# A change to a kernel

A Trainium2 kernel in raw Bass. Each change is traced through the code before it is run; then its result is given, and at the end why.

## The inputs

From the reference program:

~~~python
D_MODEL = 1024
BATCH = 1
SEQ = 512
DEPTH = 2
N_MIXERS = 2
N_SUB = 3
D_FF = 2816
MLSTM_HEADS = 8
MLSTM_DQK = D_MODEL // (2 * MLSTM_HEADS)
MLSTM_DV = D_MODEL // MLSTM_HEADS
MLSTM_CHUNK = 64
CONV_WIDTH = 4
MLSTM_QK_COLS = 2 * MLSTM_HEADS * MLSTM_DQK
MLSTM_V_COLS = MLSTM_HEADS * MLSTM_DV
MLSTM_PROJ = MLSTM_QK_COLS + 2 * MLSTM_V_COLS + 2 * MLSTM_HEADS
DIL_GROUPS = ((128, 1), (512, 4), (2048, 16))
N_GROUPS = len(DIL_GROUPS)
ATTN_HEADS = 8
ATTN_HEAD_DIM = D_MODEL // ATTN_HEADS
ATTN_PROJ = N_GROUPS * 3 * ATTN_HEADS * ATTN_HEAD_DIM
ALPHA = (2 * DEPTH) ** 0.25
BETA = (8 * DEPTH) ** -0.25
LN_EPS = 1e-5
RMS_EPS = 1e-6
N_MLSTM_LAYERS = (DEPTH + 1) // 2
N_ATTN_LAYERS = DEPTH // 2
kernel_name = 'hybrid_mlstm_dilated_attn_macaron_deepnorm_adaln'
_drawn_inputs = setup_inputs
def setup_inputs(seed: int = 0) -> dict:
    key = jax.random.key(seed)
    ks = jax.random.split(key, 20)
    na, nb_ = N_MLSTM_LAYERS, N_ATTN_LAYERS
    x = jax.random.normal(ks[0], (BATCH, SEQ, D_MODEL), jnp.float32)
    c = jax.random.normal(ks[1], (BATCH, D_MODEL), jnp.float32)
    ada_w = _dense(ks[2], D_MODEL, (DEPTH, D_MODEL, N_SUB * 3 * D_MODEL), 0.1)
    ada_b = 0.01 * jax.random.normal(ks[3], (DEPTH, N_SUB * 3 * D_MODEL), jnp.float32)
    ln_g = 1.0 + 0.02 * jax.random.normal(ks[4], (DEPTH, N_SUB, D_MODEL), jnp.float32)
    ln_b = 0.02 * jax.random.normal(ks[5], (DEPTH, N_SUB, D_MODEL), jnp.float32)
    ffn_w_in = _dense(ks[6], D_MODEL, (DEPTH, 2, D_MODEL, 2 * D_FF))
    ffn_w_out = _dense(ks[7], D_FF, (DEPTH, 2, D_FF, D_MODEL), BETA)
    mlstm_w_in = jnp.concatenate([
        _dense(ks[8], D_MODEL, (na, D_MODEL, MLSTM_QK_COLS)),
        _dense(ks[9], D_MODEL, (na, D_MODEL, MLSTM_V_COLS), BETA),
        _dense(ks[10], D_MODEL, (na, D_MODEL, MLSTM_V_COLS + 2 * MLSTM_HEADS)),
    ], axis=-1)
    mlstm_gate_bias = jnp.concatenate([
        0.1 * jax.random.normal(ks[11], (na, MLSTM_HEADS), jnp.float32),
        3.0 + 3.0 * jax.random.uniform(ks[12], (na, MLSTM_HEADS), jnp.float32),
    ], axis=-1)
    mlstm_conv_w = _dense(ks[13], CONV_WIDTH, (na, CONV_WIDTH, MLSTM_QK_COLS))
    mlstm_head_gain = 1.0 + 0.02 * jax.random.normal(ks[14], (na, MLSTM_V_COLS), jnp.float32)
    mlstm_w_out = _dense(ks[15], MLSTM_V_COLS, (na, MLSTM_V_COLS, D_MODEL), BETA)
    qkv_scale = jnp.array([1.0, 1.0, BETA], jnp.float32)[:, None]
    attn_w_in = (_dense(ks[16], D_MODEL, (nb_, D_MODEL, N_GROUPS, 3, ATTN_HEADS * ATTN_HEAD_DIM)) * qkv_scale
                 ).reshape(nb_, D_MODEL, ATTN_PROJ)
    attn_w_out = _dense(ks[17], ATTN_HEADS * ATTN_HEAD_DIM, (nb_, ATTN_HEADS * ATTN_HEAD_DIM, D_MODEL), BETA)
    return {'x': x, 'c': c, 'ada_w': ada_w, 'ada_b': ada_b, 'ln_g': ln_g, 'ln_b': ln_b,
            'ffn_w_in': ffn_w_in, 'ffn_w_out': ffn_w_out, 'mlstm_w_in': mlstm_w_in,
            'mlstm_gate_bias': mlstm_gate_bias, 'mlstm_conv_w': mlstm_conv_w,
            'mlstm_head_gain': mlstm_head_gain, 'mlstm_w_out': mlstm_w_out,
            'attn_w_in': attn_w_in, 'attn_w_out': attn_w_out}
def setup_inputs(seed=0):
    import zlib
    import numpy as np
    out = dict(_drawn_inputs(seed))
    spreads = {}
    factors = {'ada_b': 5.34, 'mlstm_head_gain': 8.0}
    for name, (base, spread) in spreads.items():
        noise = np.random.default_rng([zlib.crc32(name.encode()), seed]).standard_normal(out[name].shape)
        drawn = base * np.exp(spread * noise) if base else spread * noise
        out[name] = __import__('jax').numpy.asarray(drawn.astype(out[name].dtype))
    for name, factor in factors.items():
        out[name] = (out[name] * factor).astype(out[name].dtype)
    return out
~~~

## The kernel

This version passes the check below. Parts that the changes do not touch are left out, as marked.

~~~python
import math
from contextlib import ExitStack
import concourse.bass as bass
from concourse import mybir
F32 = mybir.dt.float32
F32R = mybir.dt.float32r
ALU = mybir.AluOpType
ACT = mybir.ActivationFunctionType
AX = mybir.AxisListType
P = 128
D_MODEL = 1024
SEQ = 512
D_FF = 2816
DEPTH = 2
N_SUB = 3
NLAYERS = DEPTH * N_SUB
HEADS = 8
DQK = 64
KD = D_MODEL // P
NF = D_FF // P
# ... lines 21 to 28 left out
DIL = 4
SCALE = P ** -0.5
MASKED = -1e30
RING = 4
ATT_RING = 3
K_CHUNKS = [(0, 8), (8, 8), (16, 6)]
FFN_UNITS = 2 * NF + len(K_CHUNKS) * KD
MLSTM_UNITS = 4 * KD
HEAD_UNITS = [(0, 0), (0, 1), (1, 0), (1, 1), (2, 0), (2, 1), (0, 2), (1, 2), (2, 2)]
ATT_HEAD_UNITS = len(HEAD_UNITS) * HEADS
FIRST = [0]
for _size in (FFN_UNITS, MLSTM_UNITS, FFN_UNITS, FFN_UNITS, ATT_HEAD_UNITS + KD, FFN_UNITS):
    FIRST.append(FIRST[-1] + _size)
N_UNITS = FIRST[-1]
ATT0, ATT1 = FIRST[4], FIRST[4] + ATT_HEAD_UNITS
# ... lines 44 to 49 stand in the diff
G1_COL, G2_COL = 7 * P, 11 * P
SEG = [0, 512, 896, 1152, 1280]
class Pos:
    def __init__(self, first, step=0, i=None):
        self.first, self.step, self.i = first, step, i
    def __add__(self, n):
        return Pos(self.first + n, self.step, self.i)
    def __sub__(self, n):
        return self + -n
    def __mul__(self, n):
        return Pos(self.first * n, self.step * n, self.i)
    def __floordiv__(self, n):
        assert self.step % n == 0
        return Pos(self.first // n, self.step // n, self.i)
    def __mod__(self, n):
        assert self.step % n == 0
        return self.first % n
    @property
    def at(self):
        return self.i * self.step + self.first if self.step else self.first
def at(first, step, i):
    return Pos(first, step, i) if i is not None else Pos(first)
def pos(x):
    return x if isinstance(x, Pos) else Pos(x)
def wait(eng, sem, count):
    count = pos(count)
    if count.step:
        assert count.first > 0, "a wait in a loop must be for a positive count"
    elif count.first <= 0:
        return
    eng.wait_ge(sem, count.at)
def one(index):
    return bass.ds(pos(index).at, 1)
def slot_of(u):
    u = pos(u)
    return (u - ATT0) % ATT_RING if ATT0 <= u.first < ATT1 else u % RING
def fill_of(u):
    u = pos(u)
    if u.first < ATT0:
        return u // RING + 1
    if u.first < ATT1:
        return (u - ATT0) // ATT_RING + (ATT0 // RING + 1)
    extra = ATT_HEAD_UNITS // ATT_RING if (u - ATT1) % RING < ATT_RING else 0
    return (u - ATT1) // RING + (ATT0 // RING + extra + 1)
def units_before(u):
    u = pos(u)
    if ATT0 + ATT_RING <= u.first < ATT1 + ATT_RING:
        return u - (ATT_RING - 1)
    if u.first == ATT1 + ATT_RING:
        return pos(0)
    return u - (RING - 1)
def trunk(nc, x, c, ada_w, ada_b, ln_g, ln_b, ffn_w_in, ffn_w_out, mlstm_w_in, mlstm_gate_bias,
          mlstm_conv_w, mlstm_head_gain, mlstm_w_out, attn_w_in, attn_w_out, out):
    stack = ExitStack()
    with stack:
        def keep(ctx, name, shape, dt=F32):
            return ctx.enter_context(nc.sbuf_tensor(name, shape, dt))
        def sb(name, shape, dt=F32):
            return keep(stack, name, shape, dt)
        def sem(name):
            return stack.enter_context(nc.semaphore(name))
        xres = sb("xres", [P, KD, SEQ])
        xh = sb("xh", [P, KD, SEQ], F32R)
        xl = sb("xl", [P, KD, SEQ], F32R)
        w_raw = sb("w_raw", [P, RING, KD, P])
        w_hi = sb("w_hi", [P, RING, KD, P], F32R)
        w_lo = sb("w_lo", [P, RING, KD, P], F32R)
        ada_t = sb("ada_t", [P, ADA_RING, CHUNK])
        ada_acc = sb("ada_acc", [P, CHUNK])
        ident = sb("ident", [P, P])
        ones = sb("ones", [P, P])
        cols = sb("cols", [P, 3, P])
        mod = sb("mod", [P, NLAYERS * 3 * KD])
        gate_c = sb("gate_c", [P, NLAYERS * KD])
        mul_c = sb("mul_c", [P, NLAYERS * KD])
        add_c = sb("add_c", [P, NLAYERS * KD])
        cond = sb("cond", [P, KD])
# ... lines 127 to 132 left out
        sq = sb("sq", [P, SEQ])
        st = sb("st", [P, 2, 5, 2])
        with ExitStack() as r:
            duo = keep(r, "duo", [P, 2, SEQ])
        acc = sb("acc", [P, 2, SEQ])
# ... lines 138 to 143 stand in the diff
        with ExitStack() as r:
            sig = keep(r, "sig", [P, HEADS, SEQ])
            qk = keep(r, "qk", [P, KD, SEQ])
            vtok = keep(r, "vtok", [P, NB, D_MODEL])
            with ExitStack() as rr:
# ... lines 149 to 182 left out
        ln_t = acc[:, :, 0:HALF]
        ln_m = ada_acc[:, :].rearrange("p (j q) -> p j q", q=HALF)
        psum = stack.enter_context(nc.psum_tensor("psum", [P, 8, SEQ], F32))
        def y_of(h):
            return yv[:, h, :] if h < 2 else qk[:, h // 2 - 1 + (HEADS // 2) * (h % 2), :]
        decay_d = nc.dram_tensor("decay_d", [HEADS, SEG[NB] + SEQ], F32, kind="Internal").ap()
        joint_d = nc.dram_tensor("joint_d", [2, SEQ], F32, kind="Internal").ap()
        share_d = nc.dram_tensor("share_d", [SEQ], F32, kind="Internal").ap()
        s_rows, s_xtok, s_gb = sem("rows_in"), sem("xtok_in"), sem("gate_bias_in")
        s_const, s_mask, s_tok = sem("consts_made"), sem("mask_steps"), sem("start_values")
        s_colsT, s_cols, s_cond = sem("cols_transposed"), sem("cols_made"), sem("cond_made")
# ... lines 194 to 199 stand in the diff
        s_sg, s_gu, s_hh, s_hl = sem("silu_gate"), sem("hidden"), sem("hidden_high"), sem("hidden_ready")
        s_z, s_sq, s_acc1, s_acc2 = sem("z_tiles"), sem("z_squares"), sem("z_sums"), sem("zz_sums")
        s_tail = sem("first_half_tiles")
        s_stat, s_mom, s_sd, s_rstd, s_bc = (sem("ln_sums"), sem("ln_moment_steps"), sem("ln_sd"),
                                             sem("ln_rstd"), sem("ln_rows_spread"))
# ... lines 205 to 229 left out
        s_fT, s_fo, s_fo2, s_out = (sem("out_transposed"), sem("out_by_act"), sem("out_by_dve"),
                                    sem("out_stored"))
        ffn_index = {0: 0, 2: 1, 3: 2, 5: 3}
        START = 2
        EV_START = 4
# ... lines 235 to 241 stand in the diff
            return 2 + 4 * n
        def tail(n):
            return 1 if n in ffn_index else 2
        def d0(n):
            return KD - tail(n)
# ... lines 247 to 258 left out
        def cols_of(half):
            return slice(half * HALF, (half + 1) * HALF)
        def tail_units(n):
            return 3 if n in ffn_index else 2
        def lead_limit(n):
            return ATT0 + ATT_RING if n == 3 else min(FIRST[n + 1] + RING, N_UNITS)
# ... lines 265 to 270 left out
        def unit_source(u):
            u = pos(u)
            n = max(k for k in range(NLAYERS) if FIRST[k] <= u.first)
            m = u - FIRST[n]
            if n in ffn_index:
                l, j = n // N_SUB, (n % N_SUB) // 2
                if m.first < 2 * NF:
                    col = (m // 2) * P + (m % 2) * D_FF
                    return w_in_v[l][j][:, :, bass.ds(col.at, P)]
                m = m - 2 * NF
                k0, kt = K_CHUNKS[m % 3]
                return w_out_v[l][j][:, k0:k0 + kt, bass.ds(((m // 3) * P).at, P)]
            if n == 1:
                part = m.first // KD
                col = (m - part * KD) * P + (0, V_COL, O_COL, 0)[part]
                return (ml_in_v, ml_in_v, ml_in_v, ml_out_v)[part][:, :, bass.ds(col.at, P)]
            if m.first >= ATT_HEAD_UNITS:
# ... lines 288 to 291 left out
        def ada_share(c0, d):
            if d == 0:
                return c0 + NF // 2, range(KD)
            return c0 + NF // 2 + 1 + (d - 1) // 3, (range(0, 3), range(3, 6), range(6, 8))[(d - 1) % 3]
        block = stack.enter_context(nc.Block())
        @block.sync
        def _(sp):
            def load_unit(u):
                wait(sp, s_lo, units_before(u))
                src = unit_source(u)
                sp.dma_start(w_raw[:, slot_of(u), 0:src.shape[1], :], src).then_inc(s_raw[slot_of(u)], 16)
            def load_ada(ch, ks=range(KD)):
# ... lines 304 to 326 stand in the diff
                    for j in range(4):
                        load_unit(Pos(u0 + 4 + j + start, step, i))
                    if with_ada:
                        load_ada(Pos(c0 + start // 4, step // 4, i))
                with_ada = ada_rounds(n) > 0
                r = min(ada_rounds(n) or NF, NF // 2 - 1)
                with sp.Fori(0, r) as i:
                    in_round(i, 0, 4)
                with_ada = ada_rounds(n) == NF // 2
                if r < NF // 2 - 1:
                    with sp.Fori(0, NF // 2 - 1 - r) as i:
                        in_round(i, 4 * r, 4)
                in_round(None, 4 * (NF // 2 - 1), 0)
                o0 = u0 + 2 * NF
                for d in range(KD):
# ... lines 342 to 344 left out
                    if n == 0 and d < d0(n):
                        load_ada(*ada_share(c0, d))
# ... lines 347 to 350 left out
            def attention():
# ... lines 352 to 354 left out
                with sp.Fori(0, HEADS - 1) as i:
# ... lines 356 to 365 left out
            for b in range(NB):
                sp.wait_ge(s_fo, b + 1)
                sp.wait_ge(s_fo2, b + 1)
                sp.dma_start(out[0, b * P:(b + 1) * P, :], xtok[:, b, :]).then_inc(s_out, 16)
            sp.wait_ge(s_out, 16 * NB)
        @block.gpsimd
        def _(pool):
            for w in range(2):
                nc.gpsimd.dma_start(gbias[:, w:w + 1], mlstm_gate_bias[0, w * HEADS:(w + 1) * HEADS].unsqueeze(1)
                                    ).then_inc(s_gb, 16)
            nc.gpsimd.memset(ident[:, :], 0.0).then_inc(s_const, 1)
            nc.gpsimd.memset(ones[:, :], 1.0).then_inc(s_const, 1)
# ... lines 378 to 380 left out
            nc.gpsimd.affine_select(out=ident[:, :], in_=ident[:, :], compare_op=ALU.not_equal, fill=1.0,
# ... lines 382 to 386 left out
            def z_sums(n):
                tiles = [(d, slice(0, SEQ), d) for d in range(d0(n))]
                for half in range(2):
                    tiles += [(d0(n) + i, cols_of(half), d0(n) + tail(n) * half + i) for i in range(tail(n) - 1)]
                for a, (d, c, k) in enumerate(tiles):
                    pool.wait_ge(s_z, z_before(n) + k + 1)
                    pool.wait_ge(s_acc1, acc_before(n) + a + 1)
                    nc.gpsimd.tensor_tensor(acc[:, 0, c], acc[:, 0, c], xres[:, d, c], ALU.add).then_inc(s_acc1, 1)
                    pool.wait_ge(s_sq, sq_before(n) + k + 1)
                    pool.wait_ge(s_acc2, acc_before(n) + a + 1)
                    nc.gpsimd.tensor_tensor(acc[:, 1, c], acc[:, 1, c], sq[:, c], ALU.add).then_inc(s_acc2, 1)
# ... lines 398 to 441 left out
        def _(act):
            def high(u):
# ... lines 444 to 446 left out
                nc.scalar.activation(w_hi[:, s], w_raw[:, s], ACT.Copy).then_inc(s_hi, 1)
            def square(n, d):
                wait(act, s_z, d + (z_before(n) + 1))
                wait(act, s_acc2, d + (acc_before(n) + 1))
                nc.scalar.activation(sq[:, :], xres[:, one(d), :], ACT.Square).then_inc(s_sq, 1)
# ... lines 452 to 461 left out
            def high_x(n, half, d, src):
                nc.scalar.activation(xh[:, d, cols_of(half)], src, ACT.Identity,
                                     bias=add_c[:, d + n * KD:d + n * KD + 1],
                                     scale=mul_c[:, d + n * KD:d + n * KD + 1]).then_inc(s_xhi, 1)
            def ln_tiles(n, half, ds):
                for d in ds:
                    src = ln_t[:, d % 2, :]
# ... lines 469 to 471 left out
                    nc.scalar.activation(xres[:, d, cols_of(half)], src, ACT.Identity,
                                         bias=cols[:, 0, 48 + n * KD + d:49 + n * KD + d],
                                         scale=cols[:, 0, n * KD + d:n * KD + d + 1]).then_inc(s_xnew, 1)
# ... lines 475 to 490 left out
            def ffn(n):
                u0, h0 = FIRST[n], NF * ffn_index[n]
                act.wait_ge(s_xnew, xnew_before(n))
                with act.Fori(0, NF // 2) as i:
                    for j in range(2):
# ... lines 496 to 502 left out
                        nc.scalar.activation(hh[:, one(f), :], duo[:, j:j + 1, :], ACT.Copy).then_inc(s_hh, 1)
# ... lines 504 to 512 left out
            def gates():
# ... lines 514 to 518 left out
                nc.scalar.activation(grow[:, 2, :], grow[:, 2, :], ACT.Ln, bias=ones[0:HEADS, 0:1]).then_inc(s_ga, 1)
                act.wait_ge(s_gr, 7)
                nc.scalar.activation(decay[:, SEG[NB]:], grow[:, 5, :], ACT.Exp, scale=-1.0).then_inc(s_ga, 1)
            def mlstm():
                n, u0, e0 = 1, FIRST[1], ev_before(1)
                act.wait_ge(s_xnew, xnew_before(n))
                act.wait_ge(s_gin, 32)
                nc.scalar.activation(g_hi[:, :, :], g_raw[:, :, :], ACT.Copy).then_inc(s_ghi, 1)
                for half in range(2):
                    for j in range(4):
# ... lines 529 to 531 left out
                        nc.scalar.activation(duo[:, j % 2, :], psum[:, j, :], ACT.Copy).then_inc(s_ev, 1)
# ... lines 533 to 537 left out
                with act.Fori(0, 2) as i:
                    for j in range(4):
# ... lines 540 to 542 left out
                        nc.scalar.activation(duo[:, j % 2, :], psum[:, j, :], ACT.Copy).then_inc(s_ev, 1)
                        high(m + (u0 + 4))
                def gate_out(h):
                    act.wait_ge(s_unit, u0 + 2 * KD + h + 1)
                    nc.scalar.activation(sig[:, h, :], psum[:, 6, :], ACT.Copy).then_inc(s_ev, 1)
# ... lines 548 to 583 left out
                for h in range(HEADS):
                    act.wait_ge(s_y2, h + 1)
                    nc.scalar.activation(xh[:, h, :], y_of(h), ACT.Copy).then_inc(s_yh, 1)
# ... lines 587 to 592 left out
            def attention():
                n, e0 = 4, ev_before(4)
                act.wait_ge(s_xnew, xnew_before(n))
                def head(t, prev):
                    for j in range(9):
# ... lines 598 to 600 left out
                        src = psum[:, j % 3, :]
                        if g:
                            src = src.rearrange("p (i r) -> p r i", r=DIL)
                        if which < 2:
                            if which == 0 and g == 0:
                                wait(act, s_as, t)
                            dst = (qT, kT)[which][:, g, :]
                        else:
                            wait(act, s_vt, t * 3 + (START + KD + g - 1))
                            dst = duo[:, g % 2, :]
                        if g:
                            dst = dst.rearrange("p (r i) -> p r i", r=DIL)
                        nc.scalar.activation(dst, src, ACT.Copy).then_inc(s_ev, 1)
# ... lines 614 to 644 left out
                def prob_out(t):
                    wait(act, s_pt, t + 1)
                    for bank in (3, 5):
                        b0 = (bank - 3) * 4
                        nc.scalar.activation(probT[:, b0:b0 + 4, :].rearrange("p b q -> p (b q)"),
                                             psum[:, bank, :], ACT.Copy).then_inc(s_pta, 1)
                def out_copy(t):
                    wait(act, s_o, t + 1)
                    nc.scalar.activation(yn[:, :], psum[:, 7, :], ACT.Copy).then_inc(s_on, 1)
                def out_high(t):
                    wait(act, s_oe, t + 1)
                    nc.scalar.activation(yh[:, one(t), :], yn[:, :].unsqueeze(1), ACT.Copy).then_inc(s_yh, 1)
# ... lines 657 to 662 left out
                token_exps(t)
                prob_out(t)
                out_copy(t)
                out_high(t)
                for d in range(d0(n)):
# ... lines 668 to 675 stand in the diff
            for half in range(2):
                for d in range(KD):
                    act.wait_ge(s_xnew, d + 1)
                    high_x(0, half, d, xres[:, d, cols_of(half)])
            ffn(0)
# ... lines 681 to 685 left out
            for b in range(NB):
                act.wait_ge(s_fT, 2 * b + 1)
                nc.scalar.activation(xtok[:, b, 0:SEQ], psum[:, 2 * b, :], ACT.Copy).then_inc(s_fo, 1)
        @block.vector
        def _(dve):
            def low(u):
                s = slot_of(u)
                wait(dve, s_hi, pos(u) + 1)
                nc.vector.tensor_tensor(w_lo[:, s], w_raw[:, s], w_hi[:, s].bitcast(F32),
                                        ALU.subtract).then_inc(s_lo, 1)
            def ada(ch, ks=range(KD)):
# ... lines 697 to 703 stand in the diff
                                                ALU.mult).then_inc(s_ada, 1)
                    else:
                        wait(dve, s_ada, ch * KD + k)
                        nc.vector.scalar_tensor_tensor(out=ada_acc[:, :], in0=ada_t[:, s, :],
                                                       scalar=cond[:, k:k + 1], in1=ada_acc[:, :],
                                                       op0=ALU.mult, op1=ALU.add).then_inc(s_ada, 1)
            def mod_column(ch):
                ch = pos(ch)
                l = ch.first // CHUNKS
                wait(dve, s_modp, ch + 1)
                nc.vector.tensor_tensor(mod[:, bass.ds((ch * 4).at, 4)], psum[:, 7, 0:4],
                                        cols[:, 1 + l, bass.ds(((ch - l * CHUNKS) * 4).at, 4)],
                                        ALU.add).then_inc(s_mod, 1)
            def derive(n, weight):
                c0, d0 = 3 * KD * n, der_before(n)
                wait(dve, s_mod, min((c0 + 5 * KD) // 4, 2 * CHUNKS))
                nc.vector.tensor_scalar(gate_c[:, n * KD:(n + 1) * KD], mod[:, c0 + 2 * KD:c0 + 3 * KD], 1.0,
                                        weight / ALPHA, ALU.add, ALU.mult).then_inc(s_der, 1)
# ... lines 722 to 724 left out
                nc.vector.scalar_tensor_tensor(out=mul_c[:, k1:k1 + KD], in0=mod[:, c1 + KD:c1 + 2 * KD],
                                               scalar=1.0, in1=cols[:, 0, n * KD:(n + 1) * KD],
                                               op0=ALU.add, op1=ALU.mult).then_inc(s_der, 1)
                nc.vector.scalar_tensor_tensor(out=add_c[:, k1:k1 + KD], in0=mod[:, c1 + KD:c1 + 2 * KD],
                                               scalar=1.0, in1=cols[:, 0, 48 + n * KD:48 + (n + 1) * KD],
                                               op0=ALU.add, op1=ALU.mult).then_inc(s_der, 1)
                dve.wait_ge(s_der, d0 + 3)
                nc.vector.tensor_tensor(add_c[:, k1:k1 + KD], add_c[:, k1:k1 + KD], mod[:, c1:c1 + KD],
                                        ALU.add).then_inc(s_der, 1)
            def clear_sums(n):
                dve.wait_ge(s_der, der_before(n) + 1)
                nc.vector.memset(acc[:, 0, :], 0.0).then_inc(s_acc1, 1)
                nc.vector.memset(acc[:, 1, :], 0.0).then_inc(s_acc2, 1)
            def z_tile(n, d, bank, unit):
                dve.wait_ge(s_unit, unit + 1)
                dve.wait_ge(s_xnew, xnew_before(n))
                nc.vector.scalar_tensor_tensor(out=xres[:, d, :], in0=psum[:, bank, :],
                                               scalar=gate_c[:, n * KD + d:n * KD + d + 1], in1=xres[:, d, :],
                                               op0=ALU.mult, op1=ALU.add).then_inc(s_z, 1)
            def z_tail(n, half, unit):
                c = cols_of(half)
                for i in range(tail(n)):
# ... lines 747 to 751 left out
                    nc.vector.scalar_tensor_tensor(out=xres[:, d, c], in0=psum[:, tail_bank(n, half, i), c],
                                                   scalar=gate_c[:, n * KD + d:n * KD + d + 1], in1=xres[:, d, c],
                                                   op0=ALU.mult, op1=ALU.add).then_inc(s_z, 1)
            def ln_moments(n, half):
                k = 3 * (2 * n + half)
                dve.wait_ge(s_stat, 2 * n + half + 1)
                nc.vector.tensor_scalar(st[:, half, 0, :], psum[:, 6 + half, 0:2], -1 / D_MODEL, None, ALU.mult
                                        ).then_inc(s_mom, 1)
                dve.wait_ge(s_mom, k + 1)
                nc.vector.tensor_tensor(st[:, half, 1, :], st[:, half, 0, :], st[:, half, 0, :], ALU.mult
                                        ).then_inc(s_mom, 1)
                dve.wait_ge(s_mom, k + 2)
                nc.vector.scalar_tensor_tensor(out=st[:, half, 2, :], in0=psum[:, 6 + half, 2:4], scalar=1 / D_MODEL,
                                               in1=st[:, half, 1, :], op0=ALU.mult, op1=ALU.subtract
# ... lines 766 to 769 left out
            def low_x(n, half, d, src):
                k = 2 * KD * n + KD * half + d + 1
                nc.vector.tensor_scalar(ln_m[:, d % 2, :], src, mul_c[:, d + n * KD:d + n * KD + 1],
                                        add_c[:, d + n * KD:d + n * KD + 1], ALU.mult, ALU.add).then_inc(s_xm, 1)
# ... lines 774 to 777 left out
            def ln_tiles(n, half, ds):
                k = 2 * KD * n + KD * half
                for a in ds[::2]:
                    for d in (a, a + 1):
                        if n + 1 < NLAYERS:
                            dve.wait_ge(s_xhi, 2 * KD + k + d - 1)
                        dve.wait_ge(s_xnew, KD + k + d - 1)
                        dve.wait_ge(s_bc, 2 * n + half + 1)
                        nc.vector.tensor_tensor(ln_t[:, d % 2, :], psum[:, 6 + half, 0:HALF], xres[:, d, cols_of(half)],
                                                ALU.add).then_inc(s_t, 1)
                    for d in (a, a + 1):
                        dve.wait_ge(s_t, k + d + 1)
                        nc.vector.tensor_tensor(ln_t[:, d % 2, :], ln_t[:, d % 2, :], psum[:, 6 + half, HALF:],
                                                ALU.mult).then_inc(s_tn, 1)
# ... lines 792 to 795 left out
            def layer_norm(n):
# ... lines 797 to 799 left out
                if n == 0:
                    mod_column(ada_chunks(n) + NF // 2 + 2)
                ln_moments(n, 0)
                if tail_units(n) == 3 and lead:
                    low(lead.pop(0))
                ln_inverse(n, 0)
                ln_tiles(n, 0, (0, 1))
                if lead:
                    low(lead.pop(0))
                z_tail(n, 1, last)
                ln_tiles(n, 0, (2, 3))
                if lead:
                    low(lead.pop(0))
# ... lines 813 to 816 left out
            def ffn(n):
                u0, h0, c0 = FIRST[n], NF * ffn_index[n], ada_chunks(n)
                dve.wait_ge(s_x, 2 * (n + 1) * KD)
                def in_round(i, start, with_ada):
                    for j in range(2):
# ... lines 822 to 825 left out
                        nc.vector.tensor_tensor(duo[:, j, :], duo[:, j, :], psum[:, 2 * j + 1, :],
                                                ALU.mult).then_inc(s_gu, 1)
                        low(u + 4)
# ... lines 829 to 860 left out
            def gates():
                steps = [0]
                def step(ins):
# ... lines 864 to 866 left out
                dve.wait_ge(s_gb, 32)
# ... lines 868 to 892 left out
            def mlstm():
# ... lines 894 to 898 left out
                for half in range(2):
                    for j in range(4):
# ... lines 901 to 904 left out
                        nc.vector.tensor_scalar(conv[:, s, :], duo[:, s, :], tap(3), None, ALU.mult).then_inc(s_cx, 1)
# ... lines 906 to 926 left out
                def weigh(h):
                    dve.wait_ge(s_S, h + 1)
                    dve.wait_ge(s_dm, 4 * (h + 1))
                    for bank, lo, hi in ((0, SEG[0], SEG[1]), (1, SEG[1], SEG[2]), (2, SEG[2], SEG[4])):
                        nc.vector.scalar_tensor_tensor(out=dmat[:, h % 2, lo:hi], in0=psum[:, bank, 0:hi - lo],
                                                       scalar=DQK ** -0.5, in1=dmat[:, h % 2, lo:hi],
                                                       op0=ALU.mult, op1=ALU.mult).then_inc(s_SD, 1)
# ... lines 934 to 937 left out
                for h in range(HEADS):
# ... lines 939 to 948 left out
                    nc.vector.scalar_tensor_tensor(out=den[:, s, :], in0=psum[:, 7, :], scalar=1 / P,
                                                   in1=den[:, s, :], op0=ALU.mult, op1=ALU.add).then_inc(s_tt, 1)
# ... lines 951 to 953 left out
                    nc.vector.tensor_tensor(y_of(h), psum[:, 3 + s, :], den[:, s, :], ALU.mult).then_inc(s_y1, 1)
                def gate(h):
                    dve.wait_ge(s_y1, h + 1)
                    dve.wait_ge(s_og, h + 1)
                    nc.vector.scalar_tensor_tensor(out=y_of(h), in0=y_of(h), scalar=cols[:, 0, 104 + h:105 + h],
                                                   in1=sig[:, h, :], op0=ALU.mult, op1=ALU.mult).then_inc(s_y2, 1)
# ... lines 960 to 973 left out
            def attention():
                n = 4
                dve.wait_ge(s_x, 2 * (n + 1) * KD)
                def head(t, prev):
                    for j in range(9):
                        m = t * 9 + j
                        low(m + (ATT0 + ATT_RING))
# ... lines 981 to 1004 left out
                def mask_scores(t):
                    wait(dve, s_as, t + 1)
                    own = lambda n_b: mask[:, 1:2, :].broadcast_to([P, n_b, P])
                    def masked(lo, n_b, bank, col, m):
                        nc.vector.tensor_tensor(prob[:, lo:lo + n_b, :],
                                                psum[:, bank, col * P:(col + n_b) * P].rearrange(
                                                    "p (b q) -> p b q", q=P), m, ALU.add).then_inc(s_am, 1)
# ... lines 1012 to 1024 left out
                    nc.vector.tensor_scalar(nb[:, :, :], mx[:, :, :], -SCALE, None, ALU.mult).then_inc(s_nb, 1)
                def class_stats(t):
# ... lines 1027 to 1033 left out
                    for g in range(2):
                        nc.vector.tensor_tensor(pd[:, g, :], pe12[:, g, :], dn[:, 1 + g, :], ALU.mult
                                                ).then_inc(s_pc, 1)
                    wait(dve, s_pc, t * 6 + 5)
                    nc.vector.tensor_tensor(pm[:, 1, :], pd[:, 0, :], pd[:, 1, :], ALU.add).then_inc(s_pc, 1)
                def token_stats(t):
# ... lines 1040 to 1045 left out
                    nc.vector.tensor_tensor(nd[:, 0, :], dn[:, 0, :], ne[:, 0, :], ALU.mult).then_inc(s_nc, 1)
                    nc.vector.tensor_tensor(nd[:, 1, :], nm[:, 1, :], ne[:, 1, :], ALU.mult).then_inc(s_nc, 1)
                    wait(dve, s_nc, t * 8 + 5)
                    nc.vector.tensor_tensor(nd[:, 0, :], nd[:, 0, :], nd[:, 1, :], ALU.add).then_inc(s_nc, 1)
# ... lines 1050 to 1052 left out
                    nc.vector.tensor_tensor(f12[:, :], ne[:, 1, :], nd[:, 1, :], ALU.mult).then_inc(s_nc, 1)
                    nc.vector.tensor_tensor(fac[:, 0, :], ne[:, 0, :], nd[:, 1, :], ALU.mult).then_inc(s_fac, 1)
                def scale_prob(t):
                    wait(dve, s_nld, t * 16 + 16)
                    for g in range(2):
                        nc.vector.tensor_tensor(fac[:, 1 + g, :], pe12[:, g, :], pf[:, :], ALU.mult
                                                ).then_inc(s_fac, 1)
                    wait(dve, s_fac, t * 3 + 3)
                    def scaled(blk, f, shape):
                        nc.vector.tensor_tensor(blk, blk, f.unsqueeze(2).broadcast_to(shape), ALU.mult
# ... lines 1063 to 1071 left out
                def out_join(t):
                    wait(dve, s_on, t + 1)
                    y = yn[:, :].rearrange("p (i r) -> p i r", r=DIL)
                    nc.vector.tensor_tensor(y, y, psum[:, 3, :].rearrange("p (r i) -> p i r", r=DIL), ALU.add
# ... lines 1076 to 1087 left out
                low(ATT1 + ATT_RING)
# ... lines 1089 to 1093 left out
                out_low(t)
                for d in range(d0(n)):
                    low(ATT1 + 4 + d)
                    z_tile(n, d, d, ATT1 + d)
                layer_norm(n)
            for k, (s, count) in enumerate(((s_z, START), (s_gu, START), (s_hl, START), (s_ev, EV_START), (s_cf, START),
                             (s_vt, START), (s_vc, START), (s_qk, START))):
                nc.vector.memset(token[:, k:k + 1], 0.0).then_inc(s, count)
            dve.wait_ge(s_colsT, 1)
            nc.vector.tensor_copy(cols[:, 0, 0:112], psum[:, 4, 0:112]).then_inc(s_tok, 1)
            nc.vector.tensor_copy(cols[:, 1, 0:104], psum[:, 4, P:P + 104]).then_inc(s_tok, 1)
            nc.vector.tensor_copy(cols[:, 2, 0:72], psum[:, 4, 2 * P:2 * P + 72]).then_inc(s_cols, 1)
            dve.wait_ge(s_const, 7)
            nc.vector.tensor_reduce(sel4[:, :], ident[:, :].rearrange("p (a b) -> p b a", b=DIL), AX.X, ALU.add
                                    ).then_inc(s_mask, 1)
            dve.wait_ge(s_mask, 1)
            nc.vector.tensor_scalar(sel4[:, :], sel4[:, :], -MASKED, MASKED, ALU.mult, ALU.add).then_inc(s_mask, 1)
            dve.wait_ge(s_mask, 2)
            nc.vector.tensor_tensor(mask[:, 2, :].rearrange("p (a b) -> p a b", b=DIL),
# ... lines 1113 to 1131 stand in the diff
                if d >= 2 or half:
                    dve.wait_ge(s_x, KD * half + d - 1)
                low_x(0, half, d, xres[:, d, cols_of(half)])
            ffn(0)
            mlstm()
            ffn(2)
# ... lines 1138 to 1144 left out
        def _(pe):
            def products(u, k, out_ap, rh, rl, start, stop):
                s = slot_of(u)
                for w, r, first, last in ((w_hi, rh, True, False), (w_hi, rl, False, False), (w_lo, rh, False, True)):
                    mm = nc.tensor.matmul(out_ap, w[:, s, k, :], r, start=start and first, stop=stop and last)
# ... lines 1150 to 1156 left out
            def first_strips(n, count):
                for half in range(2):
                    c = cols_of(half)
                    for k in range(KD):
                        pe.wait_ge(s_x, 2 * KD * n + KD * half + k + 1)
                        for j in range(count):
                            joins = half == 0 and k == JOIN[j]
                            if half == 0 and k < JOIN[j]:
                                continue
# ... lines 1166 to 1177 left out
            def halves(n, first_unit, rh, rl):
                units = [(i, q) for i in range(tail(n)) for q in range(tail_units(n) // tail(n))]
                per = len(units) // tail(n)
                for half in range(2):
# ... lines 1182 to 1201 left out
                    if half == 0 and n == 0:
                        mod_sum(ada_chunks(n) + NF // 2 + 2)
            def mod_sum(ch):
                wait(pe, s_ada, pos(ch) * KD + KD)
                for j in range(4):
                    mm = nc.tensor.matmul(psum[:, 7, j:j + 1], ada_acc[:, j * P:(j + 1) * P], ones[:, 0:1],
                                          start=True, stop=True)
                mm.then_inc(s_modp, 1)
            def sums(n, half):
# ... lines 1211 to 1215 left out
                if half and ada_rounds(n):
                    pe.wait_ge(s_mod, ada_chunks(n + 1))
                for a, last in ((0, xres[:, KD - 1, :]), (1, sq)):
                    for b in range(2):
                        t = slice((2 * half + b) * P, (2 * half + b + 1) * P)
                        dst = psum[:, 6 + half, 2 * a + b:2 * a + b + 1]
                        nc.tensor.matmul(dst, acc[:, a, t], ones[:, 0:1], start=True, stop=False)
                        mm = nc.tensor.matmul(dst, last[:, t], ones[:, 0:1], start=False, stop=True)
                mm.then_inc(s_stat, 1)
            def spread(n, half):
                pe.wait_ge(s_rstd, 2 * n + half + 1)
                for a, q in enumerate((0, 4)):
                    for b in range(2):
                        mm = nc.tensor.matmul(psum[:, 6 + half, (2 * a + b) * P:(2 * a + b + 1) * P],
                                              st[:, half, q, b:b + 1].broadcast_to([P, P]), ident[:, :],
                                              start=True, stop=True)
                mm.then_inc(s_bc, 1)
            def ffn(n):
                u0, h0, c0 = FIRST[n], START + NF * ffn_index[n], ada_chunks(n)
                pe.wait_ge(s_gu, h0)
                first_strips(n, RING)
                def in_round(i, start, with_ada):
                    for j in range(2):
# ... lines 1239 to 1241 left out
                        if with_ada and j == 0:
                            mod_sum(Pos(c0 + start, 1, i))
                r = min(ada_rounds(n), NF // 2 - 1)
# ... lines 1245 to 1247 left out
                if r < NF // 2 - 1:
                    with pe.Fori(0, NF // 2 - 1 - r) as i:
                        in_round(i, r, False)
                for d in range(d0(n)):
                    pe.wait_ge(s_z, z_before(n) + d - 1)
                    for q, (k0, kt) in enumerate(K_CHUNKS):
                        if d == 0:
                            pe.wait_ge(s_hl, h0 + k0 + kt)
                        strip(u0 + 2 * NF + 3 * d + q, 4 + d % 2, kt, hh, hl, k0, q == 0, q == 2)
# ... lines 1257 to 1261 left out
            def mlstm():
# ... lines 1263 to 1315 left out
                for h in range(HEADS):
# ... lines 1317 to 1325 left out
                    for b in range(NB):
                        mm = nc.tensor.matmul(psum[:, 5, b * P:], ones[:, :], dmat[:, s, SEG[b]:SEG[b + 1]],
# ... lines 1328 to 1336 left out
                    nc.tensor.matmul(psum[:, 7, :], ones[:, :], nsq[:, :], start=True, stop=True).then_inc(s_ms, 1)
                gate_strip(HEADS - 1)
                pe.wait_ge(s_y1, HEADS)
                for k in range(HEADS):
                    pe.wait_ge(s_yr, k + 1)
                    for d in range(4):
                        start = 2 if d == 3 else 0
                        if k < start:
                            continue
# ... lines 1346 to 1355 left out
            def attention():
# ... lines 1357 to 1376 left out
                def turn(t, g):
# ... lines 1378 to 1381 left out
                    for b in range(NB):
                        mm = nc.tensor.transpose(psum[:, 7, b * P:(b + 1) * P], duo[:, g % 2, b * P:(b + 1) * P],
                                                 ident[:, :])
# ... lines 1385 to 1399 left out
                def prob_turn(t):
                    wait(pe, s_sc, t * 3 + 3)
                    for b in range(ATT_BLOCKS):
                        mm = nc.tensor.transpose(psum[:, 3 + b // 4, (b % 4) * P:(b % 4 + 1) * P], prob[:, b, :],
                                                 ident[:, :])
                    mm.then_inc(s_pt, 1)
                def values(t):
# ... lines 1407 to 1409 left out
                    for b in range(NB):
                        dst = psum[:, 7, b * P:(b + 1) * P]
                        if b:
                            nc.tensor.matmul(dst, vt[:, 0, b - 1, :], probT[:, 2 * b - 1, :], start=True, stop=False)
                        nc.tensor.matmul(dst, vt[:, 0, b, :], probT[:, 2 * b, :], start=(b == 0), stop=True)
                    for b in range(NB):
                        dst = psum[:, 3, b * P:(b + 1) * P]
                        nc.tensor.matmul(dst, vt[:, 1, b, :], probT[:, 7 + b, :], start=True, stop=False)
                        mm = nc.tensor.matmul(dst, vt[:, 2, b, :], probT[:, 11 + b, :], start=False, stop=True)
# ... lines 1419 to 1432 left out
                values(t)
                pe.wait_ge(s_yr, 2 * HEADS)
                for d in range(3):
                    products(ATT1 + d, HEADS - 1, psum[:, d, :], yh[:, HEADS - 1, :], yl[:, HEADS - 1, :],
                             False, True).then_inc(s_unit, 1)
                for d in range(3, d0(n)):
                    strip(ATT1 + d, d, KD, yh, yl)
                halves(n, ATT1 + d0(n), yh, yl)
            pe.wait_ge(s_const, 5)
            pe.wait_ge(s_rows, 16 * 7)
            for a, rows in enumerate((112, 104, 72)):
                mm = nc.tensor.transpose(psum[:, 4, a * P:a * P + rows], rows_t[0:rows, a, :], ident[0:rows, 0:rows])
            mm.then_inc(s_colsT, 1)
            pe.wait_ge(s_xtok, 16)
            for d in range(KD):
                if d >= 4:
                    pe.wait_ge(s_xnew, d - 3)
                for b in range(NB):
# ... lines 1451 to 1458 stand in the diff
            ffn(3)
            attention()
            ffn(5)
            sums(NLAYERS - 1, 1)
            spread(NLAYERS - 1, 1)
            for b in range(NB):
                pe.wait_ge(s_xnew, xnew_before(NLAYERS) - (KD if b < NB // 2 else 0))
                for d in range(KD):
                    mm = nc.tensor.transpose(psum[:, 2 * b + d // 4, (d % 4) * P:(d % 4 + 1) * P],
                                             xres[:, d, b * P:(b + 1) * P], ident[:, :])
# ... lines 1469 to 1471 left out
_INS = ['x', 'c', 'ada_w', 'ada_b', 'ln_g', 'ln_b', 'ffn_w_in', 'ffn_w_out', 'mlstm_w_in', 'mlstm_gate_bias',
        'mlstm_conv_w', 'mlstm_head_gain', 'mlstm_w_out', 'attn_w_in', 'attn_w_out']
# ... lines 1474 to 1488 left out
~~~

## The check

Each version is built for the chip and then run in the instruction-level simulator with its race detector on. The run must end, and the outputs must be finite and agree with the reference within bounds. A version can fail by a data race, a semaphore race, a deadlock, NaN or inf, wrong values, a read of memory that it has not written, or a refusal by the build. The simulator fills memory that was never written with NaN and refuses most reads of bytes that still belong to an earlier tile.

## Change 1, to the kernel above

~~~diff
--- before.py
+++ after.py
@@ -44,6 +44,7 @@
 CHUNK = 512
 CHUNKS = N_SUB * 3 * D_MODEL // CHUNK
 ADA_RING = 4
+UPFRONT = 4
 HALF = SEQ // 2
 JOIN = (0, 0, 1, 3)
 ATT_BLOCKS = 15
@@ -138,6 +139,7 @@
         with ExitStack() as r:
             xtok = keep(r, "xtok", [P, NB, D_MODEL])
             rows_t = keep(r, "rows_t", [P, 3, P])
+            ada_first = keep(r, "ada_first", [P, KD, UPFRONT * CHUNK])
         with ExitStack() as r:
             hh = keep(r, "hh", [P, NF, SEQ], F32R)
             hl = keep(r, "hl", [P, NF, SEQ], F32R)
@@ -194,6 +196,7 @@
         s_xT = sem("x_transposed")
         s_raw = [sem(f"unit_in_slot{i}") for i in range(RING)]
         s_hi, s_lo, s_unit = sem("unit_high_made"), sem("unit_low_made"), sem("units_multiplied")
+        s_first = sem("ada_first_in")
         s_ada_in = [sem(f"ada_in_slot{i}") for i in range(ADA_RING)]
         s_ada, s_modp, s_mod, s_der = sem("ada_macs"), sem("mod_summed"), sem("mod_made"), sem("derived")
         s_xnew, s_xhi, s_xm, s_x = sem("xres_tiles"), sem("x_high"), sem("x_modulated"), sem("x_ready")
@@ -235,7 +238,7 @@
         def ev_before(n):
             return EV_START + (0 if n == 1 else 3 * KD)
         def ada_chunks(n):
-            return {0: 4, 1: CHUNKS, 2: CHUNKS, 3: CHUNKS + NF // 2}.get(n, 2 * CHUNKS)
+            return {0: UPFRONT, 1: CHUNKS, 2: CHUNKS, 3: CHUNKS + NF // 2}.get(n, 2 * CHUNKS)
         def ada_rounds(n):
             return {0: NF // 2, 2: NF // 2, 3: CHUNKS - NF // 2}.get(n, 0)
         def der_before(n):
@@ -304,23 +307,21 @@
                 ch = pos(ch)
                 l = ch.first // CHUNKS
                 for k in ks:
-                    wait(sp, s_ada, ch * KD + (k - ADA_RING + 1))
+                    if ch.step or ch.first > UPFRONT or k >= ADA_RING:
+                        wait(sp, s_ada, ch * KD + (k - ADA_RING + 1))
                     src = ada_w[l, k * P:(k + 1) * P, bass.ds(((ch - l * CHUNKS) * CHUNK).at, CHUNK)]
                     sp.dma_start(ada_t[:, k % ADA_RING, :], src).then_inc(s_ada_in[k % ADA_RING], 16)
-            def rows(dst, src):
-                sp.dma_start(dst, src).then_inc(s_rows, 16)
-            rows(rows_t[0:48, 0, :], ln_g.rearrange("l s (t q) -> (l s t) q", q=P))
-            rows(rows_t[48:96, 0, :], ln_b.rearrange("l s (t q) -> (l s t) q", q=P))
-            rows(rows_t[96:104, 0, :], c.rearrange("b (t q) -> (b t) q", q=P))
-            rows(rows_t[104:112, 0, :], mlstm_head_gain.rearrange("b (t q) -> (b t) q", q=P))
-            rows(rows_t[0:72, 1, :], ada_b[0].rearrange("(t q) -> t q", q=P))
-            rows(rows_t[72:104, 1, :], mlstm_conv_w[0].rearrange("j (t q) -> (j t) q", q=P))
-            rows(rows_t[0:72, 2, :], ada_b[1].rearrange("(t q) -> t q", q=P))
+            def load_first(k):
+                sp.dma_start(ada_first[:, k, :], ada_w[0, k * P:(k + 1) * P, 0:UPFRONT * CHUNK]).then_inc(s_first, 16)
+            for k in range(4):
+                load_first(k)
             sp.dma_start(xtok[:, :, :], x[0].rearrange("(b p) d -> p b d", p=P)).then_inc(s_xtok, 16)
-            for ch in range(4):
-                load_ada(ch)
+            for k in (4, 5):
+                load_first(k)
             for u in range(RING):
                 load_unit(u)
+            for k in (6, 7):
+                load_first(k)
             def ffn(n):
                 u0, c0 = FIRST[n], ada_chunks(n)
                 def in_round(i, start, step):
@@ -668,8 +669,20 @@
                     high(ATT1 + 4 + d)
                     square(n, d)
                 layer_norm(n)
+            def rows(dst, src):
+                act.dma_start(dst, src).then_inc(s_rows, 16)
+            rows(rows_t[0:48, 0, :], ln_g.rearrange("l s (t q) -> (l s t) q", q=P))
+            rows(rows_t[48:96, 0, :], ln_b.rearrange("l s (t q) -> (l s t) q", q=P))
+            rows(rows_t[96:104, 0, :], c.rearrange("b (t q) -> (b t) q", q=P))
+            rows(rows_t[104:112, 0, :], mlstm_head_gain.rearrange("b (t q) -> (b t) q", q=P))
+            rows(rows_t[0:72, 1, :], ada_b[0].rearrange("(t q) -> t q", q=P))
+            rows(rows_t[72:104, 1, :], mlstm_conv_w[0].rearrange("j (t q) -> (j t) q", q=P))
+            rows(rows_t[0:72, 2, :], ada_b[1].rearrange("(t q) -> t q", q=P))
             act.wait_ge(s_cols, 1)
             nc.scalar.activation(cond[:, :], cols[:, 0, 96:104], ACT.Silu).then_inc(s_cond, 1)
+            for d in range(KD):
+                act.wait_ge(s_xT, d + 1)
+                nc.scalar.activation(xres[:, d, :], psum[:, d % 4, :], ACT.Copy).then_inc(s_xnew, 1)
             for u in range(RING):
                 high(u)
             act.wait_ge(s_der, 2)
@@ -697,7 +710,7 @@
                 ch = pos(ch)
                 for k in ks:
                     s = k % ADA_RING
-                    wait(dve, s_ada_in[s], ch * 32 + 16 * (k // ADA_RING + 1))
+                    wait(dve, s_ada_in[s], (ch - UPFRONT) * 32 + 16 * (k // ADA_RING + 1))
                     if k == 0:
                         wait(dve, s_modp, ch)
                         nc.vector.tensor_scalar(ada_acc[:, :], ada_t[:, s, :], cond[:, 0:1], None,
@@ -1113,19 +1126,25 @@
                                     mask[:, 1, :].rearrange("p (a b) -> p a b", b=DIL),
                                     sel4[:, :].unsqueeze(1).broadcast_to([P, P // DIL, DIL]), ALU.add
                                     ).then_inc(s_mask, 1)
-            for d in range(KD):
-                dve.wait_ge(s_xT, d + 1)
-                nc.vector.tensor_copy(xres[:, d, :], psum[:, d % 4, :]).then_inc(s_xnew, 1)
             dve.wait_ge(s_cond, 1)
-            for u in range(RING):
-                if u == 0:
-                    for ch in range(4):
-                        ada(ch)
-                        mod_column(ch)
-                    dve.wait_ge(s_mod, 4)
-                    nc.vector.tensor_scalar(mul_c[:, 0:KD], mod[:, KD:2 * KD], 1.0, None, ALU.add).then_inc(s_der, 1)
-                    nc.vector.tensor_copy(add_c[:, 0:KD], mod[:, 0:KD]).then_inc(s_der, 1)
-                low(u)
+            total = ada_first[:, 0, :]
+            for k in range(KD):
+                if k == 6:
+                    for u in range(RING):
+                        low(u)
+                dve.wait_ge(s_first, 16 * (k + 1))
+                if k == 0:
+                    nc.vector.tensor_scalar(total, total, cond[:, 0:1], None, ALU.mult).then_inc(s_ada, UPFRONT)
+                else:
+                    dve.wait_ge(s_ada, UPFRONT * k)
+                    nc.vector.scalar_tensor_tensor(out=total, in0=ada_first[:, k, :], scalar=cond[:, k:k + 1],
+                                                   in1=total, op0=ALU.mult, op1=ALU.add).then_inc(s_ada, UPFRONT)
+            dve.wait_ge(s_modp, UPFRONT)
+            nc.vector.tensor_tensor(mod[:, 0:2 * KD], psum[:, 7, 0:2 * KD], cols[:, 1, 0:2 * KD], ALU.add
+                                    ).then_inc(s_mod, UPFRONT)
+            dve.wait_ge(s_mod, UPFRONT)
+            nc.vector.tensor_scalar(mul_c[:, 0:KD], mod[:, KD:2 * KD], 1.0, None, ALU.add).then_inc(s_der, 1)
+            nc.vector.tensor_copy(add_c[:, 0:KD], mod[:, 0:KD]).then_inc(s_der, 1)
             dve.wait_ge(s_der, 2)
             for half, d in [(h, d) for h in range(2) for d in range(KD)]:
                 dve.wait_ge(s_xnew, d + 1)
@@ -1451,8 +1470,11 @@
                     mm = nc.tensor.transpose(psum[:, d % 4, b * P:(b + 1) * P], xtok[:, b, d * P:(d + 1) * P],
                                              ident[:, :])
                 mm.then_inc(s_xT, 1)
-            for ch in range(4):
-                mod_sum(ch)
+            pe.wait_ge(s_ada, UPFRONT * KD)
+            for j in range(2 * KD):
+                mm = nc.tensor.matmul(psum[:, 7, j:j + 1], ada_first[:, 0, j * P:(j + 1) * P], ones[:, 0:1],
+                                      start=True, stop=True)
+            mm.then_inc(s_modp, UPFRONT)
             ffn(0)
             mlstm()
             ffn(2)
~~~

### Trace

1. The hunks in order.
 - Hunk 1 adds `UPFRONT = 4`.
 - Hunk 2 adds `ada_first` [P, 8, 2048] in the scope of `xtok` and `rows_t`, which `hh`/`hl` reuse.
 - Hunk 3 adds the semaphore `s_first`.
 - Hunk 4 renames the 4 in `ada_chunks`.
 - Hunk 5, on SP: `load_ada` skips its wait for early slots of chunk `UPFRONT` only in a call without a loop step; the row loads leave; eight `load_first` DMAs increment `s_first`, placed around the `xtok` and unit loads.
 - Hunk 6, on ACT: seven row DMAs, then the copy of psum banks 0-3 into `xres`, incrementing `s_xnew`.
 - Hunk 7 shifts the `s_ada_in` counts in `ada`.
 - Hunk 8, on DVE: the `xres` copy leaves; eight wide steps over `ada_first` replace 32 small ones, each adding 4 to `s_ada`; one `mod` add gives 4 to `s_mod`.
 - Hunk 9, on PE: 16 matmuls from `ada_first[:, 0]` into bank 7, with 4 added to `s_modp`.

2. Space. `xtok` takes 4*1024*4 = 16 KiB, `rows_t` 1.5 KiB and `ada_first` 8*2048*4 = 64 KiB, 81.5 KiB in all. `hh` and `hl` take 22*512*4 = 44 KiB each, 88 KiB from the same base. The new scope stays below an extent that already exists, so the peak does not grow by these lines. Data that must live through `ffn(0)`, such as `mask` or `gbias`, cannot lie in those 88 KiB.

3. Can `hh` or `hl` overwrite `ada_first` while it is read? DVE's last write precedes `s_ada` = 32; PE waits `pe.wait_ge(s_ada, UPFRONT * KD)` = 32, multiplies, and raises `s_modp`. DVE waits `s_modp` >= 4 before `mod`, `s_der` and `low_x`; `s_x` then gates the `ffn(0)` matmuls, and the `hh` writes come after those through the `s_unit`/`s_gu` chain. The reuse is ordered.

4. Row loads on ACT. Seven DMAs still give `s_rows` 112, and PE waits `16 * 7`, the full total. Nothing between them depends on a partial count. `rows_t` has disjoint row ranges in each of its three planes. This is HWDGE from ACT, a legal queue for plain copies.

5. The `xres` copy on ACT. For d = 0, PE transposes into bank 0 and raises `s_xT` to 1; ACT waits 1 and copies, giving `s_xnew` 1. For d = 4, PE waits `s_xnew` >= 1 before reusing bank 0; for d = 7 it waits 4. ACT holds the only increments printed for `s_xnew`. The other readers, `dve.wait_ge(s_xnew, d + 1)` before `low_x` and the same wait in ACT before `high_x`, cover the change of engine.

6. Is there a cycle at the start? ACT needs `s_cols`, from DVE after `s_colsT`, from PE after `s_rows`, whose DMAs ACT issued earlier. DVE at k == 6 runs `low(0..3)`, needing `s_hi` from ACT, which needs `s_raw` loads that SP issues without a wait, since `units_before` is not positive for u < 4. SP issues the last two `load_first` without waiting. No cycle shows.

7. The counts of `s_ada`, `s_modp` and `s_mod`. Formerly 4 chunks gave 32, 4 and 4; now 8 steps of 4 give 32, and single increments of 4 give the others. For chunk 4, `ada` waits `s_modp` >= 4, and at k = 1 `s_ada` >= 33. `mod_sum` waits 40. All agree with the old positions.

8. `load_ada` and `s_ada_in`. The looped call has step 1 and first 4, so it waits `s_ada` >= 29 + k: k = 0 gives 29, met at 32; k = 4 gives 33, after the first step on slot 0. `ada` then waits (4-4)*32+16 = 16 for k = 0..3 and 32 for k = 4..7. Chunk 5 waits 48 and 64. The old first 128 per slot is gone together with its loads. The second load of a slot is issued only after the step that consumed the first, so these per-slot counts never have two loads in flight.

9. The new `s_first`. The writers are `sp.dma_start(ada_first[:, k, :], ...).then_inc(s_first, 16)` for k = 0..7, issued with no wait between them. The reader is `dve.wait_ge(s_first, 16 * (k + 1))`, taken at 16, 32, ..., 128. What ties the value 16 to k = 0? Each source is 128 partitions by 8 KiB, so 16 engines each post a +1. With k = 0 and k = 1 in flight, the count may reach 16 with, say, 14 posts from load 0 and 2 from load 1, while two engines' share of load 0 is still missing. The Trainium skill's DMA page says just this: two DMAs in flight sharing one semaphore let a wait for 16·(k+1) pass before DMA k has landed, and completion is not FIFO per issuing engine.

10. Could other waits close it? Before its first step DVE waits for `s_cond`, `s_mask`, `s_const` and `s_colsT`; these depend on the row DMAs on ACT's queue, on Pool's constants and on `cond`, none on a `load_first`. DVE's `low` at k = 6 waits for units, issued after loads 4 and 5, but it comes after the waits for 16 to 96, and the units are issued before loads 6 and 7. SP never waits before issuing loads 6 and 7. Only the wait for 128 at k = 7 is a full total. The waits at 16 through 112 can be met by mixed increments, and the reads `in0=ada_first[:, k, :]` rest on them alone.

11. The contrast within the code: `s_raw` and `s_ada_in` are arrays with one semaphore per slot, and `s_rows`, `s_gb` and `s_out` are awaited at their whole totals. `s_first` is the one printed semaphore awaited at partial totals with several loads in flight.

12. Remaining operands. `total` in place is ordered by `wait_ge(s_ada, UPFRONT * k)`. PE reads columns j*128 for j < 16, 2048 in all. `psum[:, 7, 0:16]` plus `cols[:, 1, 0:16]` has one PSUM input and fits `mod[:, 0:16]`, the same columns as four `mod_column` calls. Each bank-7 matmul is its own group with `start=True`, so clearing bits loses nothing.

13. Weighing. The arithmetic, space and order of the new path hold; the fault is the shared `s_first`, met at DVE's first wait for 16. The values would probably still come out right if loads complete in issue order, so the detector's complaint about the wait comes before any wrong number. The forecast is a semaphore race; the remaining doubt is whether the detector treats DMAs of one queue as ordered, which the Trainium skill does not support.

Verdict before the run: it fails with a semaphore race (chance of passing: 22 in 100).

### Result

The version failed with a semaphore race.

~~~text
SemaphoreRace: DVE (I-3128) waits for semaphore $117 ada_first_in >= 16, which can be met by SP (I-52) (incremented it to 16) and also by SP (I-64) (incremented it to 128): on hardware the wait may pass after either.
~~~

## Trying a fix

Step 9 found this fault: DVE's wait for `ada_first_in` >= 16 is the k = 0 wait, I-52 brings 16 and I-64 brings 128, the total of all eight loads. Each load needs its own semaphore, so the early steps can still overlap later loads.

~~~diff
--- before.py
+++ after.py
@@ -197,5 +197,5 @@
         s_raw = [sem(f"unit_in_slot{i}") for i in range(RING)]
         s_hi, s_lo, s_unit = sem("unit_high_made"), sem("unit_low_made"), sem("units_multiplied")
-        s_first = sem("ada_first_in")
+        s_first = [sem(f"ada_first_in{k}") for k in range(KD)]
         s_ada_in = [sem(f"ada_in_slot{i}") for i in range(ADA_RING)]
         s_ada, s_modp, s_mod, s_der = sem("ada_macs"), sem("mod_summed"), sem("mod_made"), sem("derived")
@@ -313,5 +313,5 @@
                     sp.dma_start(ada_t[:, k % ADA_RING, :], src).then_inc(s_ada_in[k % ADA_RING], 16)
             def load_first(k):
-                sp.dma_start(ada_first[:, k, :], ada_w[0, k * P:(k + 1) * P, 0:UPFRONT * CHUNK]).then_inc(s_first, 16)
+                sp.dma_start(ada_first[:, k, :], ada_w[0, k * P:(k + 1) * P, 0:UPFRONT * CHUNK]).then_inc(s_first[k], 16)
             for k in range(4):
                 load_first(k)
@@ -1133,5 +1133,5 @@
                     for u in range(RING):
                         low(u)
-                dve.wait_ge(s_first, 16 * (k + 1))
+                dve.wait_ge(s_first[k], 16)
                 if k == 0:
                     nc.vector.tensor_scalar(total, total, cond[:, 0:1], None, ALU.mult).then_inc(s_ada, UPFRONT)
~~~

Each of the eight semaphores receives one increment of 16 and is awaited at 16, its full total, so no other load can meet the wait. Data order, tile space and all other counts stay the same. Seven more semaphores are needed; the failing one had number 117, so 256 likely leaves room. A second fault may hide behind the first, most likely where the `xres` copy moved to ACT, but the printed waits appear to order it. Chance of passing: 80 in 100.

The patched version passed the check.

The pass confirms that one semaphore per load removes the race, and that no further fault stops this version in the simulator; the patched version was not run on a chip. The patch cures the fault: all eight loads stay in flight together and no part of the change is given up. The price is seven more semaphores, which the build accepted. No other printed place needs mending.

## Why change 1 failed

The deciding rule is on the Trainium skill's DMA page: a DMA's 16 is up to sixteen separate +1 writes, completion is not FIFO per issuing engine, and two DMAs in flight on one semaphore can meet a wait before the earlier one has landed.

Before the change these loads went through `load_ada`, with one semaphore per slot in `s_ada_in`. A slot's next load was issued only behind `wait(sp, s_ada, ...)`, after the step that had consumed the previous one.

A chip could be harmed too. `tensor_scalar(total, total, cond[:, 0:1], ...)` could read part of `ada_first[:, 0, :]` before it lands; the page reports such stale partitions on trn2. For this kernel that is not run.

The trace in hindsight. Steps 9 and 10 decided it and hold: posts of two loads can fill the first wait together, and no other wait closes the gap.

The result settles the doubt of step 13 for these loads: the detector does not take their increments of one semaphore, from one SP queue, as ordered. The message confirms the first wait; the waits for 32 to 112 are not named in it.

Step 3's chain through `s_unit`/`s_gu`, step 6's `s_raw` wait in `high`, and step 8's call of `ada` in the loop rest partly on left-out lines. The trace named no second fault, and the patched version met none.

To carry over. When a change issues several DMAs onto one semaphore, check for each wait which increments it does not count. Each of those is safe if it is ordered after the wait, or after the increments that the wait counts. If it is ordered after neither, wait for the full total, order the later DMAs behind the wait, or give the loads that can be in flight together semaphores of their own, as this patch does.
